# A change to a kernel

A Trainium2 kernel in Tile. Each change is traced through the code before it is run; then its result is given, and at the end why.

## The reference

~~~python
import jax, jax.numpy as jnp
from jax import lax
import numpy as np
D_MODEL = 1024
BATCH = 1
SEQ = 2048
DEPTH = 1
CHUNK = 64
Q_BLOCK = 2 * CHUNK
HEAD_DIM = 64
MIX_WIDTH = D_MODEL
RWKV_WIDTH = MIX_WIDTH // 2
SB_WIDTH = MIX_WIDTH - RWKV_WIDTH
RWKV_HEADS = RWKV_WIDTH // HEAD_DIM
SB_HEADS = SB_WIDTH // HEAD_DIM
DECAY_LORA = 64
AAA_LORA = 64
GATE_LORA = 128
D_FF = 4 * D_MODEL
RMS_EPS = 1e-5
GN_EPS = 64e-5
RWKV_COLS = 3 * RWKV_WIDTH + DECAY_LORA + AAA_LORA + GATE_LORA
SB_COLS = 3 * SB_WIDTH
IN_COLS = RWKV_COLS + SB_COLS
kernel_name = "hybrid_rwkv7_stickbreak_block"
def _rmsnorm(x, g):
    xf = x.astype(jnp.float32)
    y = xf * lax.rsqrt(jnp.mean(xf * xf, axis=-1, keepdims=True) + RMS_EPS)
    return (y * g.astype(jnp.float32)).astype(x.dtype)
def _token_shift(p):
    return jnp.pad(p[:, :-1], ((0, 0), (1, 0), (0, 0)))
def _rwkv7_time_mix(p, mu, w0, w_decay_up, a0, w_aaa_up, w_gate_up, k_k, k_a, r_k, gn_w, gn_b):
    B, T, _ = p.shape
    H, dh = RWKV_HEADS, HEAD_DIM
    p = p + mu * (_token_shift(p) - p)
    W = RWKV_WIDTH
    splits = [W, 2 * W, 3 * W, 3 * W + DECAY_LORA, 3 * W + DECAY_LORA + AAA_LORA]
    r, k, v, xw, xa, xg = jnp.split(p, splits, axis=-1)
    w = -jax.nn.softplus(-(w0 + jnp.tanh(xw) @ w_decay_up)) - 0.5
    a = jax.nn.sigmoid(a0 + xa @ w_aaa_up)
    g = jax.nn.sigmoid(xg) @ w_gate_up
    def heads(t):
        return t.reshape(B, T, H, dh).astype(jnp.float32)
    r, w, k, v, a = heads(r), heads(w), heads(k), heads(v), heads(a)
    kk = k * k_k.reshape(H, dh).astype(jnp.float32)
    kk = kk / jnp.maximum(jnp.sqrt(jnp.sum(kk * kk, axis=-1, keepdims=True)), 1e-12)
    k = k * (1.0 + (a - 1.0) * k_a.reshape(H, dh).astype(jnp.float32))
    decay = jnp.exp(-jnp.exp(w))
    def step(S, inp):
        r_t, d_t, k_t, v_t, a_t, b_t = inp
        sa = jnp.einsum('bhvk,bhk->bhv', S, a_t)
        S = S * d_t[:, :, None, :] + sa[..., None] * b_t[:, :, None, :] + v_t[..., None] * k_t[:, :, None, :]
        return S, jnp.einsum('bhvk,bhk->bhv', S, r_t)
    def seq_first(t):
        return jnp.swapaxes(t, 0, 1)
    S0 = jnp.zeros((B, H, dh, dh), jnp.float32)
    xs = (seq_first(r), seq_first(decay), seq_first(k), seq_first(v), seq_first(-kk), seq_first(kk * a))
    _, y = lax.scan(step, S0, xs)
    y = jnp.swapaxes(y, 0, 1)
    mean = jnp.mean(y, axis=-1, keepdims=True)
    var = jnp.mean(jnp.square(y - mean), axis=-1, keepdims=True)
    y = (y - mean) * lax.rsqrt(var + GN_EPS) * gn_w.reshape(H, dh).astype(jnp.float32) + gn_b.reshape(H, dh).astype(jnp.float32)
    bonus = jnp.sum(r * k * r_k.astype(jnp.float32), axis=-1, keepdims=True) * v
    out = (y + bonus).reshape(B, T, RWKV_WIDTH) * g.astype(jnp.float32)
    return out.astype(p.dtype)
def _stick_breaking_attention(p, sb_gain):
    B, T, _ = p.shape
    H, dh = SB_HEADS, HEAD_DIM
    q, k, v = jnp.split(p, 3, axis=-1)
    def to_heads(t):
        return t.reshape(B, T, H, dh).transpose(0, 2, 1, 3)
    q, k, v = to_heads(q), to_heads(k), to_heads(v)
    scale = HEAD_DIM ** -0.5
    outs = []
    for blk in range(T // Q_BLOCK):
        start = blk * Q_BLOCK
        end = start + Q_BLOCK
        z = jnp.einsum('bhqd,bhkd->bhqk', q[:, :, start:end], k[:, :, :end]).astype(jnp.float32) * scale
        causal = jnp.arange(end)[None, :] < (start + jnp.arange(Q_BLOCK))[:, None]
        log_beta = jax.nn.log_sigmoid(z)
        log_keep = jnp.where(causal, log_beta - z, 0.0)
        log_a = log_beta + lax.cumsum(log_keep, axis=3, reverse=True) - log_keep
        att = jnp.where(causal, jnp.exp(log_a), 0.0)
        outs.append(jnp.einsum('bhqk,bhkd->bhqd', att.astype(v.dtype), v[:, :, :end]))
    o = jnp.concatenate(outs, axis=2).transpose(0, 2, 1, 3).astype(jnp.float32)
    o = o * lax.rsqrt(jnp.mean(o * o, axis=-1, keepdims=True) + RMS_EPS) * sb_gain.reshape(H, dh).astype(jnp.float32)
    return o.reshape(B, T, SB_WIDTH).astype(p.dtype)
def setup_inputs(seed: int = 0) -> dict:
    key = jax.random.key(seed)
    ks = jax.random.split(key, 21)
    n = jax.random.normal
    f32 = jnp.float32
    return {
        "x": n(ks[0], (BATCH, SEQ, D_MODEL), f32),
        "ln1_g": 1.0 + 0.02 * n(ks[1], (DEPTH, D_MODEL), f32),
        "w_in": n(ks[2], (DEPTH, D_MODEL, IN_COLS), f32) * D_MODEL ** -0.5,
        "tok_mu": jax.random.uniform(ks[3], (DEPTH, RWKV_COLS), f32),
        "w0": jax.random.uniform(ks[4], (DEPTH, RWKV_WIDTH), f32, -6.0, -1.0),
        "w_decay_up": n(ks[5], (DEPTH, DECAY_LORA, RWKV_WIDTH), f32) * 0.5 * DECAY_LORA ** -0.5,
        "a0": 0.1 * n(ks[6], (DEPTH, RWKV_WIDTH), f32),
        "w_aaa_up": n(ks[7], (DEPTH, AAA_LORA, RWKV_WIDTH), f32) * 0.5 * AAA_LORA ** -0.5,
        "w_gate_up": n(ks[8], (DEPTH, GATE_LORA, RWKV_WIDTH), f32) * GATE_LORA ** -0.5,
        "k_k": 0.85 + 0.05 * n(ks[9], (DEPTH, RWKV_WIDTH), f32),
        "k_a": 1.0 + 0.05 * n(ks[10], (DEPTH, RWKV_WIDTH), f32),
        "r_k": 0.1 * n(ks[11], (DEPTH, RWKV_HEADS, HEAD_DIM), f32),
        "gn_w": 1.0 + 0.02 * n(ks[12], (DEPTH, RWKV_WIDTH), f32),
        "gn_b": 0.02 * n(ks[13], (DEPTH, RWKV_WIDTH), f32),
        "sb_gain": 1.0 + 0.02 * n(ks[14], (DEPTH, SB_WIDTH), f32),
        "w_out": n(ks[15], (DEPTH, MIX_WIDTH, D_MODEL), f32) * MIX_WIDTH ** -0.5,
        "ln2_g": 1.0 + 0.02 * n(ks[16], (DEPTH, D_MODEL), f32),
        "w_up": n(ks[17], (DEPTH, D_MODEL, D_FF), f32) * D_MODEL ** -0.5,
        "w_down": n(ks[18], (DEPTH, D_FF, D_MODEL), f32) * 0.5 * D_FF ** -0.5,
        "lnf_g": 1.0 + 0.02 * n(ks[19], (D_MODEL,), f32),
    }
def reference(x, ln1_g, w_in, tok_mu, w0, w_decay_up, a0, w_aaa_up, w_gate_up, k_k, k_a, r_k,
              gn_w, gn_b, sb_gain, w_out, ln2_g, w_up, w_down, lnf_g):
    for l in range(DEPTH):
        h = _rmsnorm(x, ln1_g[l])
        p = h @ w_in[l]
        y_rwkv = _rwkv7_time_mix(p[..., :RWKV_COLS], tok_mu[l], w0[l], w_decay_up[l], a0[l],
                                 w_aaa_up[l], w_gate_up[l], k_k[l], k_a[l], r_k[l], gn_w[l], gn_b[l])
        y_sb = _stick_breaking_attention(p[..., RWKV_COLS:], sb_gain[l])
        x = x + jnp.concatenate([y_rwkv, y_sb], axis=-1) @ w_out[l]
        h = _rmsnorm(x, ln2_g[l])
        x = x + jnp.square(jax.nn.relu(h @ w_up[l])) @ w_down[l]
    return _rmsnorm(x, lnf_g)
_first_inputs = setup_inputs
def setup_inputs(seed=0):
    import zlib
    import numpy as np
    out = dict(_first_inputs(seed))
    spreads = {}
    factors = {'ln1_g': 2.93,
     'w_decay_up': 8.0,
     'a0': 4.336,
     'k_k': 3.642,
     'k_a': 3.353,
     'gn_w': 8.0,
     'gn_b': 8.0,
     'sb_gain': 5.301,
     'ln2_g': 5.735,
     'lnf_g': 2.844}
    for name, (base, spread) in spreads.items():
        noise = np.random.default_rng([zlib.crc32(name.encode()), seed]).standard_normal(out[name].shape)
        drawn = base * np.exp(spread * noise) if base else spread * noise
        out[name] = __import__('jax').numpy.asarray(drawn.astype(out[name].dtype))
    for name, factor in factors.items():
        out[name] = (out[name] * factor).astype(out[name].dtype)
    return out
_narrow_inputs = setup_inputs
def setup_inputs(seed=0):
    out = dict(_narrow_inputs(seed))
    wider = {'k_k': 5.69, 'gn_w': 5.6, 'gn_b': 5.51, 'sb_gain': 5.52, 'lnf_g': 3.21}
    for name, times in wider.items():
        mean = out[name].mean()
        out[name] = (mean + times * (out[name] - mean)).astype(out[name].dtype)
    return out
_drawn_inputs = setup_inputs
def setup_inputs(seed=0):
    import zlib
    import numpy as np
    out = dict(_drawn_inputs(seed))
    spreads = {}
    factors = {}
    for name, (base, spread) in spreads.items():
        noise = np.random.default_rng([zlib.crc32(name.encode()), seed]).standard_normal(out[name].shape)
        drawn = base * np.exp(spread * noise) if base else spread * noise
        out[name] = __import__('jax').numpy.asarray(drawn.astype(out[name].dtype))
    for name, factor in factors.items():
        out[name] = (out[name] * factor).astype(out[name].dtype)
    return out
~~~

## The kernel

This version passes the check below. Parts that the changes do not touch are left out, as marked.

~~~python
from contextlib import ExitStack
import numpy as np
import concourse.bass as bass
import concourse.tile as tile
from concourse import mybir
from concourse.masks import make_identity
F32 = mybir.dt.float32
F32R = mybir.dt.float32r
BF16 = mybir.dt.bfloat16
AF = mybir.ActivationFunctionType
ALU = mybir.AluOpType
PS = bass.MemoryType.PSUM
T, D, FF = 2048, 1024, 4096
def split_w(nc,pool,tag,src,shape,name,bufs=2,hi_eng='act',fbufs=None):
    wf=pool.tile(shape,F32,tag=tag+"f",name=name+"f",bufs=fbufs or bufs)
    nc.sync.dma_start(out=wf,in_=src)
    hi=pool.tile(shape,F32R,tag=tag+"h",name=name+"h",bufs=bufs)
    lo=pool.tile(shape,F32R,tag=tag+"l",name=name+"l",bufs=bufs)
    if hi_eng=='act': nc.scalar.copy(hi,wf)
    else: nc.vector.tensor_copy(out=hi,in_=wf)
    nc.gpsimd.tensor_tensor(out=lo,in0=wf,in1=hi.bitcast(F32),op=ALU.subtract)
    return hi,lo
def mm3(nc,ps,lh,ll,rh,rl,first,last):
    nc.tensor.matmul(ps,lhsT=lh,rhs=rh,start=first,stop=False)
    nc.tensor.matmul(ps,lhsT=lh,rhs=rl,start=False,stop=False)
    nc.tensor.matmul(ps,lhsT=ll,rhs=rh,start=False,stop=last)
def rstd_of(nc,pool,ssq,n,eps,consts,name,shape=[128,1],rt=""):
    ms=pool.tile(shape,F32,tag="ms"+rt,name="ms"+name,bufs=4)
    nc.gpsimd.tensor_scalar(ms,ssq,1.0/n,eps,ALU.mult,ALU.add)
    rs=pool.tile(shape,F32,tag="rs"+rt,name="rs"+name,bufs=4)
    nc.gpsimd.tensor_tensor(out=rs,in0=ms,in1=consts['mhalf'][:,0:1].to_broadcast(shape) if shape[1]>1 else consts['mhalf'][:,0:1],op=ALU.pow)
    return rs
def norm_T(nc,pool,psT,xt,gb,hT,tt,consts,name,tag='tr',bufs=1,inplace=False,jtag='junk',jbufs=1,xn=None):
    junk=pool.tile([128,1024],BF16,tag=jtag,name="junk"+name,bufs=jbufs)
    ssq=pool.tile([128,1],F32,tag="ssq",name="ssq"+name,bufs=4)
    nc.scalar.activation(junk,xt,AF.Square,accum_out=ssq)
    rs=rstd_of(nc,pool,ssq,D,1e-5,consts,name,rt='x')
    if inplace: xn=xt
    elif xn is None: xn=pool.tile([128,1024],F32,tag="xn",name="xn"+name,bufs=bufs)
# ... lines 40 to 42 left out
    for g in range(2):
        ps=psT.tile([128,4,128],F32,tag=tag,name=f"tr{name}{g}",bufs=2)
# ... lines 45 to 53 left out
def stage3(tc,consts,x,ys,w_out,g2,w_up,w_down,gf,gnw,gnb,gaincol,out,x2d,VB=1):
    yd,vrd,bond,gd,sbd=ys
    nc=tc.nc; V=nc.vector; P=nc.gpsimd; A=nc.scalar; TE=nc.tensor
    with ExitStack() as ctx:
        rctx=ExitStack()
        rp=rctx.enter_context(tc.tile_pool(name="s3r",bufs=1,reuse_waits="tile",side="right"))
        wol=rp.tile([128,8,1024],F32R,name="wol")
        gnwb=rp.tile([128,512],F32,name="gnw"); gnbb=rp.tile([128,512],F32,name="gnb")
        nc.sync.dma_start(out=gnwb,in_=gnw.to_broadcast([128,512]))
        nc.sync.dma_start(out=gnbb,in_=gnb.to_broadcast([128,512]))
        sp0=ctx.enter_context(tc.tile_pool(name="s3",bufs=1,reuse_waits="tile"))
        pp=ctx.enter_context(tc.tile_pool(name="p3",bufs=1,reuse_waits="tile",space=PS))
        hTs={}; accs={}
        def mixed(gt,sp,rp):
            n=f"{gt}"; rows=slice(128*gt,128*gt+128)
            yt=rp.tile([128,1024],F32,tag="yin",name="y3_"+n,bufs=2)
            vt=rp.tile([128,512],F32,tag="vin",name="v3_"+n,bufs=VB)
            gt_=rp.tile([128,512],F32,tag="gin",name="g3_"+n,bufs=VB)
            bo=rp.tile([128,8],F32,tag="bin",name="b3_"+n,bufs=2)
# ... lines 73 to 76 left out
            m=rp.tile([128,8],F32,tag="gm",name="gm"+n,bufs=2)
# ... lines 78 to 80 left out
            s=rp.tile([128,16],F32,tag="gs",name="gs"+n,bufs=2)
            for k in (1,0):
                sq=rp.tile([128,8,64],F32,tag="gsq",name=f"gsq{n}{k}",bufs=1)
# ... lines 84 to 96 left out
        def prep(half,tt,sp,rp):
            gt=half*8+tt
            yt=mixed(gt,sp,rp)
            xt=rp.tile([128,1024],F32,tag="xin",name=f"x3_{gt}",bufs=2)
            nc.sync.dma_start(out=xt,in_=x[128*gt:128*gt+128])
            yh=sp.tile([128,8,128],F32R,tag="yh",name=f"yh{gt}",bufs=2)
            yl=sp.tile([128,8,128],F32R,tag="yl",name=f"yl{gt}",bufs=2)
            for g in range(2):
                ps=pp.tile([128,4,128],F32,tag="tr",name=f"ytr{gt}{g}",bufs=2)
# ... lines 106 to 110 left out
        def outproj(half,tt,wo,ready):
            gt=half*8+tt; yh,yl,xt=ready
            dst=xt if half else accs[0][tt]
            pss=[pp.tile([128,512],F32,tag="dn",name=f"op{gt}{n}",bufs=3) for n in range(2)]
            for n,kt in [(n,kt) for n in range(2) for kt in range(8)]:
                mm3(nc,pss[n],yh[:,kt],yl[:,kt],wo[0][n][:,kt],wo[1][:,kt,512*n:512*n+512],kt==0,kt==7)
            for n in range(2):
                V.tensor_tensor(out=dst[:,512*n:512*n+512],in0=pss[n],in1=xt[:,512*n:512*n+512],op=ALU.add)
            if half==1: nc.sync.dma_start(out=x2d[128*tt:128*tt+128],in_=dst)
        g2b=sp0.tile([128,1024],F32,name="g2b"); nc.sync.dma_start(out=g2b,in_=g2.to_broadcast([128,1024]))
        def new_h(half,b):
            hTs[half,b]=[sp0.tile([128,8,512],F32R,tag=f"hT{b}{k}",name=f"hT{half}{b}{k}") for k in range(2)]
        def up(half,c,sp):
            gs=[]; ws=[]
            for f in range(2):
                ft=2*c+f
                gs.append([sp.tile([128,1024],F32R,tag=f"g{k}{f}",name=f"g{k}{half}{ft}",bufs=2) for k in "hl"])
                ws.append(split_w(nc,mw,"wu",w_up[ft],[128,8,128],f"wu{half}{ft}"))
            for f,b in ([(0,0),(1,0),(0,1),(1,1)] if c==0 else [(0,0),(0,1),(1,0),(1,1)]):
                wh,wl=ws[f]; gh,gl=gs[f]; n=f"{half}{2*c+f}{b}"; bl=slice(512*b,512*b+512)
                hT=hTs[half,b]
                ps=pp.tile([128,512],F32,tag="up",name="up"+n,bufs=3)
                for kt in range(8):
                    mm3(nc,ps,wh[:,kt],wl[:,kt],hT[0][:,kt],hT[1][:,kt],kt==0,kt==7)
                r=sp.tile([128,512],F32,tag="r",name="r"+n,bufs=2)
                A.activation(r,ps,AF.Relu)
                A.activation(gh[:,bl],r,AF.Square)
                m=sp.tile([128,512],F32,tag="m",name="m"+n,bufs=2)
# ... lines 139 to 141 left out
        def down(half,c,gs,sp,after=None):
            ws=[split_w(nc,sp,"wd",w_down[128*(2*c+f):128*(2*c+f)+128],[128,1024],f"wd{half}{2*c+f}",hi_eng='dve') for f in range(2)]
            for tt in range(8):
                for n in range(2):
                    ps=pp.tile([128,512],F32,tag="dn",name=f"dn{half}{c}{tt}{n}",bufs=3)
                    for f in range(2):
                        gh,gl=gs[f]; wh,wl=ws[f]
                        mm3(nc,ps,gh[:,128*tt:128*tt+128],gl[:,128*tt:128*tt+128],wh[:,512*n:512*n+512],wl[:,512*n:512*n+512],f==0,f==1)
                    a=accs[half][tt][:,512*n:512*n+512]
                    V.tensor_tensor(out=a,in0=a,in1=ps,op=ALU.add)
                if after: after(tt)
        def final(half,tt,sp):
            a=accs[half][tt]
            o=sp.tile([128,1024],F32,tag="xn",name=f"fo{half}{tt}",bufs=2)
            ssq=sp.tile([128,1],F32,tag="ssq",name=f"fssq{half}{tt}",bufs=4)
            A.activation(o,a,AF.Square,accum_out=ssq)
            rs=rstd_of(nc,sp,ssq,D,1e-5,consts,f"f{half}{tt}")
            V.scalar_tensor_tensor(out=o,in0=a,scalar=rs,in1=gfb,op0=ALU.mult,op1=ALU.mult)
            nc.sync.dma_start(out=out[1024*half+128*tt:1024*half+128*tt+128],in_=o)
        accs[0]=[sp0.tile([128,1024],F32,tag=f"acc{i}",name=f"acc0_{i}") for i in range(8)]
        mw=ctx.enter_context(tc.tile_pool(name="s3u",bufs=1,reuse_waits="tile"))
        with tc.tile_pool(name="s3w",bufs=1,reuse_waits="tile") as wp:
            new_h(0,0)
            wo=[[sp0.tile([128,8,512],F32R,tag=f"hT1{n}",name=f"wo{n}") for n in range(2)],None]
            wo[1]=wol
            for n,k in [(n,k) for n in range(2) for k in range(4)]:
                sl=slice(512*n,512*n+512); ks=slice(2*k,2*k+2)
                src=rp.tile([128,2,512],F32,tag="xin",name=f"wor{n}{k}",bufs=2)
# ... lines 170 to 179 left out
            def norm2(tt):
                if tt==4: new_h(0,1)
                norm_T(nc,wp,pp,accs[0][tt],g2b,hTs[0,tt//4],tt%4,consts,f"m0{tt}",xn=rp.tile([128,1024],F32,tag="xin",name=f"xnm0{tt}",bufs=2) if tt>4 else None)
# ... lines 183 to 190 left out
        gfb=ctx.enter_context(tc.tile_pool(name="s3g",bufs=1,reuse_waits="tile",side="right")).tile([128,1024],F32,name="gfb"); nc.sync.dma_start(out=gfb,in_=gf.to_broadcast([128,1024]))
        with tc.tile_pool(name="s3m",bufs=1,reuse_waits="tile") as mp:
            for c in range(16):
                gs=up(0,c,mp)
                if c==15:
                    for b in range(2):
                        new_h(1,b)
                        for tt in range(4):
                            xt=mp.tile([128,1024],F32,tag="xn",name=f"x2r{b}{tt}",bufs=2)
# ... lines 200 to 202 left out
            accs[1]=[sp0.tile([128,1024],F32,tag=f"acc{i}",name=f"acc1_{i}") for i in range(8)]
# ... lines 204 to 207 left out
def mk_consts(tc,cp):
    nc=tc.nc
    c={}
    c['ident']=cp.tile([128,128],F32,name="ident"); make_identity(nc,c['ident'])
    c['mhalf']=cp.tile([128,1],F32,name="mhalf"); nc.gpsimd.memset(c['mhalf'],-0.5)
    return c
def make_hT(nc,pool,pp,x,g1col,hT,b,consts):
    for tt in range(4):
        gt=4*b+tt
        xt=pool.tile([128,1024],F32,tag="xin",name=f"x1_{gt}",bufs=2)
        nc.sync.dma_start(out=xt,in_=x[128*gt:128*gt+128])
        norm_T(nc,pool,pp,xt,g1col,hT,tt,consts,f"i{gt}")
def inproj(nc,sp,pp,w_in,ct,hT,name,hi_eng='act',bufs=1,fb=1):
    wh,wl=split_w(nc,sp,"w",w_in[ct],[128,8,128],f"w{name}",bufs=2,hi_eng=hi_eng,fbufs=fb)
    ps=pp.tile([128,512],F32,tag="mm",name=f"ip{name}",bufs=bufs)
    for kt in range(8):
        mm3(nc,ps,wh[:,kt],wl[:,kt],hT[0][:,kt],hT[1][:,kt],kt==0,kt==7)
    return ps
def stage2(tc,consts,kd,qd,vd,sbd,cfg=None):
# ... lines 227 to 229 left out
    with ExitStack() as ctx:
        sp=ctx.enter_context(tc.tile_pool(name="s2",bufs=1,reuse_waits="tile"))
        pz=ctx.enter_context(tc.tile_pool(name="p2z",bufs=1,reuse_waits="tile",space=PS))
        pp=ctx.enter_context(tc.tile_pool(name="p2",bufs=1,reuse_waits="tile",space=PS,side="right"))
        NS=g['NS']
        ss=[]
        def loadq(h,p):
            Q=sp.tile([128,2,256],F32R,tag="Q",name=f"Q{h}{p}",bufs=g['QB'])
            for i in range(2):
                nc.sync.dma_start(out=Q[64*i:64*i+64].bitcast(F32),in_=qd[h][:,:,256*p:256*p+256].rearrange("k d t -> d k t"))
            return Q
        cnt=[0,0]
        def load(hp):
            r=[]
            for j in range(2):
                h=2*hp+j
                K=sp.tile([128,2048],F32R,tag="K",name=f"K{h}",bufs=3)
                V=sp.tile([128,16,128],F32R,tag="V",name=f"V{h}",bufs=3)
                nc.sync.dma_start(out=K.bitcast(F32),in_=kd[h].rearrange("k d t -> (k d) t"))
                nc.sync.dma_start(out=V.bitcast(F32).rearrange('p t (k d) -> p t k d',k=2),in_=vd[hp][:,:,j])
                r.append((K,V))
            return r
        def attend(h,p,K,V,ots):
            Q=loadq(h,p)
            if not ss:
                for i in range(NS):
                    ss.append(sp.tile([128,1025],F32,name=f"keep{i}"))
# ... lines 257 to 262 left out
            for j in range(npiece-1,-1,-1):
                atts=[]
                for i in range(2):
# ... lines 266 to 268 left out
                    z=pz.tile([128,1024],F32,tag="z",name=f"z{n}{j}{i}",bufs=2)
# ... lines 270 to 278 left out
                    ga=sp.tile([128,1024],F32,tag="ga",name=f"ga{n}{j}{i}",bufs=g['GA'])
                    A.activation(ga[:,o:],z[:,:W],AF.Sigmoid,scale=0.125)
                    E=sp.tile([128,1025],F32,tag="E",name=f"E{n}{j}{i}",bufs=g['E'])
# ... lines 282 to 289 left out
            OT=pp.tile([128,256],F32,tag="OT",name="OT"+n,bufs=1)
            first=True
            for j,atts in allatts:
# ... lines 293 to 297 left out
                for gi,grp in enumerate(groups):
                    tr=pp.tile([128,2,256],F32,tag="tr",name=f"tr{n}{j}{gi}",bufs=3)
# ... lines 300 to 307 left out
                    th=sp.tile([128,2,256],F32R,tag="th",name=f"th{n}{j}{gi}",bufs=g["TH"])
                    tl=sp.tile([128,2,256],F32R,tag="tl",name=f"tl{n}{j}{gi}",bufs=g.get("TL",g["TH"]))
                    cnt[1]+=1
                    if g['hi'][cnt[1]%len(g['hi'])]: V_.tensor_copy(out=th[sl],in_=tr[sl])
                    else: A.copy(th[sl],tr[sl])
                    V_.tensor_tensor(out=tl[sl],in0=tr[sl],in1=th[sl].bitcast(F32),op=ALU.subtract)
                    for k,kt in enumerate(grp):
                        q0=128 if alone else 0
                        end=(kt==0)
                        TE.matmul(OT[:,q0:],lhsT=V[:,kt,:],rhs=th[:,k,q0:],start=first,stop=False,skip_group_check=True)
                        first=False
                        TE.matmul(OT[0:64,q0:],lhsT=V[:,kt,0:64],rhs=tl[:,k,q0:],start=False,stop=end,skip_group_check=True)
            V_.tensor_copy(out=ots[:,h%2],in_=OT)
        def finish(hp,p,ots):
            n=f"{hp}{p}"
            o=pp.tile([128,2,2,64],F32,tag="OT",name="o"+n,bufs=1)
            for i in range(2):
                for j in range(2):
                    TE.matmul(o[:,i,j],lhsT=ots[:,j,128*i:128*i+128],rhs=consts['ii'],start=True,stop=True)
            osb=sp.tile([128,2,128],F32,tag="osb",name="osb"+n,bufs=g["SB"])
            V_.tensor_copy(out=osb,in_=o.rearrange("p i j d -> p i (j d)"))
            nc.sync.dma_start(out=sbd[256*p:256*p+256,128*hp:128*hp+128].rearrange("(i p) d -> p i d",i=2),in_=osb)
        todo=[]
        def step():
            gen,fin=todo.pop(0)
            for _ in gen: pass
            if fin: finish(*fin)
        for hp in range(4):
            kvq=load(hp)
            for p in (range(8) if hp%2 else range(7,-1,-1)):
                ots=sp.tile([128,2,256],F32,tag="ots",name=f"ots{hp}{p}",bufs=g["OB"])
                for j in range(2):
                    gen=attend(2*hp+j,p,*kvq[j],ots)
                    next(gen)
                    todo.append((gen,(hp,p,ots) if j else None))
                    if len(todo)>g['lead']: step()
        while todo: step()
def sb_consts(tc,cp,c):
    nc=tc.nc
    c['identr']=cp.tile([128,128],F32R,name="identr"); nc.vector.tensor_copy(out=c['identr'],in_=c['ident'])
    m=cp.tile([128,128],F32R,name="cmask"); c['cmask']=m
    nc.gpsimd.memset(m.bitcast(F32),0.0)
    nc.gpsimd.affine_select(m,m.bitcast(F32),pattern=[[-1,128]],base=0,channel_multiplier=1,compare_op=ALU.is_gt,fill=-1e30)
    c['ii']=cp.tile([128,64],F32,name="ii"); nc.vector.tensor_tensor(out=c['ii'],in0=c['ident'][:,0:64],in1=c['ident'][:,64:128],op=ALU.add)
def w_in_layout(w): return np.ascontiguousarray(w.reshape(8,128,26,128).transpose(2,1,0,3))
C_DEC=float(np.exp(-0.5))
def rw_consts(tc,cp,c,smalls,wd,wa):
    nc=tc.nc
    sm=cp.tile([128,34],F32,name="smalls"); nc.sync.dma_start(out=sm,in_=smalls[:,0:34])
    c['mu']=sm[:,0:14]
    c['omu']=cp.tile([128,14],F32,name="omu"); nc.vector.tensor_scalar(c['omu'],sm[:,0:14],-1.0,1.0,ALU.mult,ALU.add)
    hv=cp.tile([128,16],F32,name="halves"); nc.vector.tensor_scalar_mul(hv,sm[:,14:30],0.5)
    c['w0h']=hv[:,0:4]; c['a0h']=hv[:,4:8]; c['kkh']=hv[:,8:12]; c['kah']=hv[:,12:16]; c['kk']=sm[:,22:26]
    c['kar']=cp.tile([128,4],F32,name="kar"); nc.vector.tensor_scalar(c['kar'],hv[:,12:16],-1.0,1.0,ALU.mult,ALU.add)
    c['sel']=cp.tile([128,2],F32,name="sel"); nc.vector.memset(c['sel'],0.0)
    nc.vector.memset(c['sel'][0:64,0:1],1.0); nc.vector.memset(c['sel'][64:128,1:2],1.0)
    c['selrk']=cp.tile([128,4,2],F32,name="selrk")
    for pr in range(4): nc.vector.tensor_scalar_mul(c['selrk'][:,pr],c['sel'],sm[:,30+pr:31+pr])
    c['wda']=cp.tile([128,512],F32,name="wda")
    nc.sync.dma_start(out=c['wda'][0:64],in_=wd); nc.sync.dma_start(out=c['wda'][64:128],in_=wa)
    c['smask']=cp.tile([128,256],F32,name="smask"); nc.vector.memset(c['smask'],1.0); nc.vector.memset(c['smask'].rearrange("p (c t) -> p c t",t=64)[:,:,0:1],0.0)
    for e in range(2):
        m=cp.tile([128,2,64],F32,name=f"pm{e}"); nc.gpsimd.memset(m,1.0)
        rc=0 if e==0 else 1
        for rows in range(2):
            for col in range(2):
                op=ALU.is_ge if col==rc else ALU.is_gt
                v=m[64*rows:64*rows+64,col]
                nc.gpsimd.affine_select(v,v,pattern=[[1,64]],base=0,channel_multiplier=-1,compare_op=op,fill=0.0)
        c[f'pm{e}']=m.rearrange('p h t -> p (h t)')
    c['rnb']=[]
    for i in range(3):
        r=cp.tile([128,4,2],F32,name=f"rnb{i}"); nc.vector.memset(r,1.0); c['rnb'].append(r)
    c['last']=cp.tile([128,14],F32,name="last"); nc.vector.memset(c['last'],0.0)
def inproj_h(nc,sp,pp,w_in,ct,hT,name,bufs=2,fb=2,WB=(2,2,2),c_hp=None):
    ps=pp.tile([128,512],F32,tag="mm",name=f"ip{name}",bufs=bufs)
    for hv in range(2):
        wf=sp.tile([128,4,128],F32,tag="wf",name=f"wf{name}{hv}",bufs=WB[0])
        nc.sync.dma_start(out=wf,in_=w_in[ct][:,4*hv:4*hv+4])
        wl=sp.tile([128,4,128],F32R,tag="wl",name=f"wl{name}{hv}",bufs=WB[2])
        wh=sp.tile([128,4,128],F32R,tag="wh",name=f"wh{name}{hv}",bufs=WB[1])
        with (c_hp or ExitStack)():
            nc.scalar.copy(wh,wf)
            nc.gpsimd.tensor_tensor(out=wl,in0=wf,in1=wh.bitcast(F32),op=ALU.subtract)
        for k in range(4):
            kt=4*hv+k
            mm3(nc,ps,wh[:,k],wl[:,k],hT[0][:,kt],hT[1][:,kt],kt==0,kt==7)
    return ps
def sb_proj(nc,sp,pp,w_in,kd,qd,vd,b,hT,c,pairs,inproj,tb=2):
    for pr in pairs:
        n=f"{b}{pr}"
        for ct,dst in ((18,kd),(14,qd)):
            ps=inproj(nc,sp,pp,w_in,ct+pr,hT,f"s{ct}"+n,bufs=tb)
            hi=sp.tile([128,512],F32R,tag="stg",name=f"hi{ct}"+n,bufs=c["SB"]); lo=sp.tile([128,512],F32R,tag="stg",name=f"lo{ct}"+n,bufs=c["SB"])
            with c['hp']():
                nc.scalar.copy(hi,ps)
                nc.vector.tensor_tensor(out=lo,in0=ps,in1=hi.bitcast(F32),op=ALU.subtract)
            for k,t in ((0,hi),(1,lo)):
                nc.sync.dma_start(out=dst[2*pr:2*pr+2,k,:,512*b:512*b+512],in_=t.bitcast(F32))
        ps=inproj(nc,sp,pp,w_in,22+pr,hT,"sv"+n,bufs=tb)
        vt=sp.tile([128,512],F32,tag="stg",name="vt"+n,bufs=c["SB"])
        with c['hp'](): nc.scalar.copy(vt,ps)
        ps=pp.tile([128,4,2,64],F32,tag="mm",name="vT"+n,bufs=tb)
        for tt in range(4):
            nc.tensor.transpose(ps[:,tt],vt[:,128*tt:128*tt+128],c['ident'])
        hi=sp.tile([128,512],F32R,tag="stg",name="vhi"+n,bufs=c["SB"]); lo=sp.tile([128,512],F32R,tag="stg",name="vlo"+n,bufs=c["SB"])
        pf=ps.rearrange("p t j d -> p (t j d)")
        with c['hp']():
            nc.scalar.copy(hi,pf)
            nc.vector.tensor_tensor(out=lo,in0=pf,in1=hi.bitcast(F32),op=ALU.subtract)
        for k,t in ((0,hi),(1,lo)):
            nc.sync.dma_start(out=vd[pr][:,4*b:4*b+4,:,k],in_=t.bitcast(F32).rearrange("p (t j d) -> p t j d",j=2,d=64))
def stage1(tc,c,x,w_in,kd,qd,vd,scr,yd,vrd,bond,gd,wg,g1,NH=8,NC=16,TB=1,WB=(2,2,2),SBP=(0,1,2,3),SB=5,LB=1,HP=800,ORD='0sgh1xy',ASE='a',YB=1):
    nc=tc.nc; V=nc.vector; A=nc.scalar; P=nc.gpsimd; TE=nc.tensor
    with ExitStack() as late:
        early=ExitStack()
        pool=lambda st,name,**k: st.enter_context(tc.tile_pool(name=name,bufs=1,reuse_waits="tile",**k))
# ... lines 425 to 427 left out
        S=c1q.tile([128,4,128],F32,name="S"); V.memset(S,0.0)
        hp=lambda: tc.high_priority(offset=HP) if HP else ExitStack()
        c['hp']=hp; c['SB']=SB
        def t512(tag,name,bufs=1,dt=F32): return sp.tile([128,512],dt,tag=tag,name=name,bufs=bufs)
        def t256(tag,name,bufs=TB): return sp.tile([128,256],F32,tag=tag,name=name,bufs=bufs)
        def shifted(ct,hT,n,tag,bufs,halves=False):
            ps=inproj_h(nc,sp,pp,w_in,ct,hT,n,WB=WB,c_hp=hp)
            with hp():
              pm=sp.tile([128,513],F32,tag="pm",name="pm"+n,bufs=2)
              P.tensor_copy(out=pm[:,0:1],in_=c['last'][:,ct:ct+1])
              A.activation(pm[:,1:513],ps,AF.Copy,scale=c['mu'][:,ct:ct+1])
              P.tensor_copy(out=c['last'][:,ct:ct+1],in_=pm[:,512:513])
              r=[]
              w=256 if halves else 512
              for i in range(512//w):
                o=sp.tile([128,w],F32,tag=tag,name=f"{tag}{n}{i}",bufs=bufs)
                V.scalar_tensor_tensor(out=o,in0=ps[:,w*i:w*i+w],scalar=c['omu'][:,ct:ct+1],in1=pm[:,w*i:w*i+w],op0=ALU.mult,op1=ALU.add)
                r.append(o)
            return r if halves else r[0]
        ucnt=[0]
        def unit(b,hf,pr,rkv,LW,DC):
            n=f"{b}{hf}{pr}"
            rnb=c['rnb'][ucnt[0]%3]; ucnt[0]+=1
            tk=slice(256*hf,256*hf+256)
            rs,ks,vs=(t[hf] for t in rkv)
            u=pp.tile([128,256],F32,tag="t",name="u"+n,bufs=2)
            a=pp.tile([128,256],F32,tag="t",name="a"+n,bufs=2)
            TE.matmul(u,lhsT=c['wda'][0:64,128*pr:128*pr+128],rhs=LW[0:64,tk],start=True,stop=True)
            TE.matmul(a,lhsT=c['wda'][64:128,128*pr:128*pr+128],rhs=LW[64:128,tk],start=True,stop=True)
            sg=t256("sg","sg"+n); A.activation(sg,u,AF.Tanh,scale=0.5,bias=c['w0h'][:,pr:pr+1])
            V.tensor_scalar(sg,sg,0.5,0.5,ALU.mult,ALU.add)
            ta=t256("ta","ta"+n); A.activation(ta,a,AF.Tanh,scale=0.5,bias=c['a0h'][:,pr:pr+1])
            V.tensor_tensor_scan(sg,c['smask'],sg,0.0,ALU.mult,ALU.add)
            Dt=sp.tile([128,4,65],F32,tag="Dt",name="Dt"+n,bufs=TB)
# ... lines 462 to 464 left out
            Di=sg; A.activation(Di,sg,AF.Exp,scale=C_DEC)
            sq=t256("sq","sq"+n,1); A.activation(sq,ks,AF.Square,scale=c['kk'][:,pr:pr+1])
            st=pp.tile([128,4,2],F32,tag="t",name="st"+n,bufs=2)
            for ch in range(4):
                ab=64 if ch%2==0 else 0
                TE.matmul(st[ab:ab+64,ch],lhsT=sq[:,64*ch:64*ch+64],rhs=c['sel'],start=True,stop=True)
            for e in range(2):
                ab=64 if e==0 else 0
                V.tensor_scalar_max(rnb[ab:ab+64,e::2],st[ab:ab+64,e::2],1e-24)
                V.reciprocal(rnb[ab:ab+64,e::2],rnb[ab:ab+64,e::2])
            km=t256("km","km"+n); V.tensor_scalar(km,ta,c['kah'][:,pr:pr+1],c['kar'][:,pr:pr+1],ALU.mult,ALU.add)
            V.tensor_tensor(out=km,in0=km,in1=ks,op=ALU.mult)
            kkh=ks; P.tensor_scalar(kkh,ks,c['kkh'][:,pr:pr+1],1.0,ALU.mult,ALU.mult)
            V.scalar_tensor_tensor(out=ta,in0=ta,scalar=1.0,in1=kkh,op0=ALU.add,op1=ALU.mult)
            AR=cqs[hf].tile([128,2,4,64],F32,tag="AR",name="AR"+n,bufs=NH//2)
            BK=sp.tile([128,2,4,64],F32,tag="BK",name="BK"+n,bufs=2)
            v4=lambda t: t.rearrange("p (c e t) -> p c e t",e=2,t=64)
            D4=Dt.rearrange("p (c e) t -> p c e t",e=2)
            V.tensor_tensor(out=AR[:,:,0:4:3],in0=v4(rs),in1=D4[:,:,:,1:65],op=ALU.mult)
            rk=rs; P.tensor_tensor(out=rk,in0=rs,in1=km,op=ALU.mult)
            V.scalar_tensor_tensor(out=AR[:,:,1:3],in0=v4(kkh),scalar=-2.0,in1=D4[:,:,:,0:64],op0=ALU.mult,op1=ALU.mult)
            V.tensor_tensor(out=BK[:,:,0:4:3],in0=v4(km),in1=v4(Di),op=ALU.mult)
            P.tensor_tensor(out=BK[:,:,1:3],in0=v4(ta),in1=v4(Di),op=ALU.mult)
            return rs,vs,rk,AR,BK,rnb
        def unit2(b,hf,pr,first,UV,DC,bon):
            n=f"{b}{hf}{pr}"
            rs,vs,rk,AR,BK,rnb=first
            vt=pp.tile([128,2,128],F32,tag="t",name="vt"+n,bufs=2)
            for i in range(2):
                TE.transpose(vt[:,i],vs[:,128*i:128*i+128],c['ident'])
            for cc in range(2):
                for e in range(2):
                    A.copy(UV[cc][64*e:64*e+64,e,2*pr:2*pr+2],vt[64*e:64*e+64,cc])
            bt=pp.tile([128,2,2],F32,tag="t",name="bt"+n,bufs=2)
            for i in range(2):
                TE.matmul(bt[:,i],lhsT=rk[:,128*i:128*i+128],rhs=c['selrk'][:,pr],start=True,stop=True)
            A.copy(bon[:,:,2*pr:2*pr+2],bt)
            P1=[cqs[hf].tile([128,2,2,128],F32,tag="P1",name=f"P1{n}{cc}",bufs=NC//2) for cc in range(2)]
            p1=[pp.tile([128,4,128],F32,tag="t",name=f"p1{n}{j}",bufs=2) for j in range(2)]
            for ch in range(4):
                for j in range(2):
                    TE.matmul(p1[j][:,ch],lhsT=BK[64*j:64*j+64,ch//2,2*(ch%2):2*(ch%2)+2],rhs=AR[64*j:64*j+64,ch//2,2*(ch%2):2*(ch%2)+2],start=True,stop=True)
            for ch in range(4):
                for j in range(2):
                    V.scalar_tensor_tensor(out=P1[ch//2][:,ch%2,j],in0=p1[j][:,ch],scalar=rnb[:,ch,j:j+1],in1=c[f'pm{ch%2}'],op0=ALU.mult,op1=ALU.mult)
            AS=sp.tile([128,2,2,32],F32,tag="AS",name="AS"+n,bufs=1)
            for cc in range(2):
                for e in range(2):
                    ab=64 if e==0 else 0
                    for q in range(2):
                        o=ab+32*q
                        (P.tensor_copy if ASE=='p' else A.copy)(out=AS[o:o+32,cc],in_=P1[cc][o:o+32,e,:,o:o+32])
            nc.sync.dma_start(out=scr['A'][b][hf][pr].rearrange("c p t -> p c t"),in_=AS.rearrange("p c j t -> p (c j) t"))
            bsv=BK.rearrange("p c (e h) t -> p (c e) (h t)",e=2); BS=BK.rearrange("p c (e h) t -> p (c e) h t",e=2)
            P.tensor_tensor(out=bsv,in0=bsv,in1=DC[:,:,pr:pr+1].to_broadcast([128,4,128]),op=ALU.mult)
            bk=pp.tile([128,4,128],F32,tag="t",name="bk"+n,bufs=2)
            for ch in range(4):
                TE.transpose(bk[:,ch],BS[:,ch],c['ident'])
            BT=[cqs[hf].tile([128,2,2,64],F32,tag="BT",name=f"BT{n}{cc}",bufs=NC//2) for cc in range(2)]
            for cc in range(2):
                V.tensor_tensor(out=BT[cc].rearrange("p c j d -> p (c j) d"),in0=bk[:,2*cc:2*cc+2].rearrange("p c (j d) -> p (c j) d",j=2),in1=rnb[:,2*cc:2*cc+2].rearrange("p c j -> p (c j)").unsqueeze(2).to_broadcast([128,4,64]),op=ALU.mult)
            return AR,BT,P1
        def solve(b,hf):
            n=f"{b}{hf}"
            Am=cqs[0].tile([128,32,32],F32,tag="Am",name="Am"+n,bufs=1)
            for k in range(2):
                nc.sync.dma_start(out=Am[64*k:64*k+64],in_=scr['A'][b][hf].rearrange("r c (b i) t -> (r c b) i t",i=32))
            X=cqs[0].tile([128,16,32],F32,tag="Xs",name="Xs"+n,bufs=1)
            P.memset(X,0.0)
            xf=X.rearrange("p j t -> p (j t)")
            for k in range(2): P.memset(xf[64*k:64*k+64,16*k:512:33],1.0)
            tm=cqs[0].tile([128,16,32],F32,tag="tm",name="tm"+n,bufs=1)
# ... lines 537 to 540 left out
            for k in range(2):
                nc.sync.dma_start(out=scr['X'][b][hf].rearrange("r c (b j) t -> (r c b) j t",j=32)[:,16*k:16*k+16],in_=X[64*k:64*k+64])
            XT=c1q.tile([128,4,4,32],F32,tag="XT",name="XT"+n,bufs=2)
            nc.sync.dma_start(out=XT.rearrange("p r c t -> p (r c) t"),in_=scr['X'][b][hf].rearrange("r c p t -> p (r c) t"))
            return XT
        def chain(b,hf,units,UV,XT,DC,bon):
            for ch in range(4):
                n=f"{b}{hf}{ch}"; e=ch%2; cc=ch//2
                ab=64 if e==0 else 0; vb=64-ab
                cr=vb; ca=ab
                if e==0:
                    W=pc.tile([128,8,64],F32,tag="ws",name="W"+n,bufs=1)
                    for h in range(8):
                        for e2 in range(2):
                            a2=64-64*e2; v2=64-a2
                            TE.matmul(W[a2:a2+64,h],lhsT=units[h//2][2][cc][v2:v2+64,e2,h%2,a2:a2+64],rhs=UV[cc][v2:v2+64,e2,h],start=True,stop=True)
                    Ws=c1q.tile([128,8,64],F32,tag="Ws",name="Ws"+n,bufs=1)
                    A.copy(Ws,W)
                X=pc.tile([128,4,2,64],F32,tag="X",name="Xp"+n,bufs=2)
                for r in range(4):
                    TE.matmul(X[:,r],lhsT=units[r][0][:,cc,2*e:2*e+2],rhs=S[:,r],start=r==0,stop=False,skip_group_check=True)
                SD=c1q.tile([128,4,64],F32,tag="SD",name="SD"+n,bufs=1)
                for j in range(2):
                    P.tensor_tensor(out=SD[64*j:64*j+64],in0=S[64*j:64*j+64,:,64*j:64*j+64],in1=DC[64*j:64*j+64,ch].unsqueeze(2).to_broadcast([64,4,64]),op=ALU.mult)
                R=c1q.tile([128,8,64],F32,tag="R",name="R"+n,bufs=1)
                X=X.rearrange("p r j d -> p (r j) d")
                Up=pc.tile([128,8,64],F32,tag="U",name="Up"+n,bufs=1)
                for q in range(2):
                    o=ab+32*q
                    if q:
                        for h in range(8):
                            P1=units[h//2][2]
                            TE.matmul(X[o:o+32,h],lhsT=P1[cc][ab:ab+32,e,h%2,ca+32:ca+64],rhs=UV[cc][ab:ab+32,e,h],start=False,stop=False,skip_group_check=True)
                    V.tensor_tensor(out=R[o:o+32],in0=X[o:o+32],in1=Ws[o:o+32],op=ALU.add)
                    for h in range(8):
                        TE.matmul(Up[o:o+32,h],lhsT=XT[o:o+32,h//2,2*cc+h%2],rhs=R[o:o+32,h],start=True,stop=True,skip_group_check=True)
                    A.copy(UV[cc][o:o+32,e],Up[o:o+32])
                Sp=pc.tile([128,4,64],F32,tag="ws",name="Sp"+n,bufs=1)
                for h in range(8):
                    j=h%2; BT=units[h//2][1]
                    TE.matmul(Sp[64*j:64*j+64,h//2],lhsT=BT[cc][:,e,j],rhs=UV[cc][:,e,h],start=h<2,stop=True,skip_group_check=True)
                for j in range(2):
                    V.tensor_tensor(out=S[64*j:64*j+64,:,64*j:64*j+64],in0=SD[64*j:64*j+64],in1=Sp[64*j:64*j+64],op=ALU.add)
                for h in range(8):
                    P1=units[h//2][2]
                    TE.matmul(X[vb:vb+64,h],lhsT=P1[cc][:,e,h%2,cr:cr+64],rhs=UV[cc][:,e,h],start=False,stop=h==7,skip_group_check=True)
                if e==0: ysb=c1q.tile([128,8,64],F32,tag="ysb",name="ysb"+n,bufs=YB)
                A.copy(ysb[vb:vb+64],X[vb:vb+64])
                if e:
                    t0=512*b+256*hf+128*cc
                    nc.sync.dma_start(out=yd[t0:t0+128],in_=ysb.rearrange("p h d -> p (h d)"))
                    for k in range(2):
                        nc.sync.dma_start(out=vrd[t0+64*k:t0+64*k+64],in_=UV[cc][64*k:64*k+64,k].rearrange("p h d -> p (h d)"))
                    nc.sync.dma_start(out=bond[t0:t0+128],in_=bon[:,cc])
        g1b=sp.tile([128,1024],F32,name="g1b"); nc.sync.dma_start(out=g1b,in_=g1.to_broadcast([128,1024]))
        def make_h(b):
            hT=[sp.tile([128,8,512],F32R,tag=f"hT{k}",name=f"hT{b}{k}",bufs=1) for k in range(2)]
            for tt in range(4):
                gt=4*b+tt; tk=slice(128*tt,128*tt+128); xs=[]
                ssq=sp.tile([128,2],F32,tag="ssq",name=f"ssq{gt}",bufs=4)
                for g in range(2):
                    xt=t512("stg",f"x1_{gt}{g}",SB); xs.append(xt)
                    nc.sync.dma_start(out=xt,in_=x[128*gt:128*gt+128,512*g:512*g+512])
                    with hp():
                        junk=sp.tile([128,512],BF16,tag="junk",name=f"junk{gt}{g}",bufs=1)
                        A.activation(junk,xt,AF.Square,accum_out=ssq[:,g:g+1])
                with hp():
                    rs=sp.tile([128,1],F32,tag="rsx",name=f"rs{gt}",bufs=4)
                    P.tensor_tensor(out=rs,in0=ssq[:,0:1],in1=ssq[:,1:2],op=ALU.add)
                    P.tensor_scalar(rs,rs,1.0/D,1e-5,ALU.mult,ALU.add)
                    P.tensor_tensor(out=rs,in0=rs,in1=c['mhalf'],op=ALU.pow)
                    for g in range(2):
                        V.scalar_tensor_tensor(out=xs[g],in0=xs[g],scalar=rs,in1=g1b[:,512*g:512*g+512],op0=ALU.mult,op1=ALU.mult)
                        ps=pp.tile([128,4,128],F32,tag="mm",name=f"tri{gt}{g}",bufs=2)
                        for j in range(4): TE.transpose(ps[:,j],xs[g][:,128*j:128*j+128],c['ident'])
                        hi=hT[0][:,4*g:4*g+4,tk]
                        A.copy(hi,ps)
                        V.tensor_tensor(out=hT[1][:,4*g:4*g+4,tk],in0=ps,in1=hi.bitcast(F32),op=ALU.subtract)
            return hT
        def lora(b,hT):
            LW=shifted(12,hT,f"w{b}","LW",LB)
            A.activation(LW[0:64],LW[0:64],AF.Tanh)
            return LW
        def pair(b,hT,pr):
            return (shifted(pr,hT,f"r{b}{pr}","rr",8,True),shifted(4+pr,hT,f"k{b}{pr}","kk",8,True),shifted(8+pr,hT,f"v{b}{pr}","vv",8,True))
        def gate(b,hT):
            GT=shifted(13,hT,f"g{b}","stg",SB)
            A.activation(GT,GT,AF.Tanh,scale=0.5)
            P.tensor_scalar(GT,GT,0.5,0.5,ALU.mult,ALU.add)
            wgs=t512("stg",f"wg{b}",SB); nc.sync.dma_start(out=wgs,in_=wg)
            for tt in range(4):
                g=pp.tile([128,512],F32,tag="mm",name=f"g{b}{tt}",bufs=2)
                TE.matmul(g,lhsT=GT[:,128*tt:128*tt+128],rhs=wgs,start=True,stop=True)
                gs=t512("stg",f"gs{b}{tt}",SB)
                A.copy(gs,g)
                nc.sync.dma_start(out=gd[512*b+128*tt:512*b+128*tt+128],in_=gs)
        sbp=lambda b,hT: sb_proj(nc,sp,pp,w_in,kd,qd,vd,b,hT,c,SBP,lambda *a,**k: inproj_h(*a,WB=WB,c_hp=hp,**k))
        sbpp=lambda b,hT,pr: sb_proj(nc,sp,pp,w_in,kd,qd,vd,b,hT,c,pr,lambda *a,**k: inproj_h(*a,WB=WB,c_hp=hp,**k))
        def half(b,hf,LW,rkv,hT=None):
            DC=c1q.tile([128,4,4],F32,tag="DC",name=f"DC{b}{hf}",bufs=2)
            bon=c1q.tile([128,2,8],F32,tag="bon",name=f"bon{b}{hf}",bufs=2)
            UV=[cqs[hf].tile([128,2,8,64],F32,tag="UV",name=f"UV{b}{hf}{cc}",bufs=2) for cc in range(2)]
            fs=[]; us=[]
            for pr in range(5):
                if pr<4:
                    if hf==0: rkv.append(pair(b,hT,pr))
                    fs.append(unit(b,hf,pr,rkv[pr],LW,DC))
                if pr>0: us.append(unit2(b,hf,pr-1,fs[pr-1],UV,DC,bon))
            XT=solve(b,hf)
            return lambda: chain(b,hf,us,UV,XT,DC,bon)
        nh=make_h(0)
        for b in range(4):
            hT=nh
            LW=lora(b,hT); rkv=[]; st={}
            def do(k):
                if k=='0': st['c0']=half(b,0,LW,rkv,hT)
                elif k=='1': st['c1']=half(b,1,LW,rkv)
                elif k=='g': gate(b,hT)
                elif k=='s': sbp(b,hT)
                elif k in 'abcd': sbpp(b,hT,('abcd'.index(k),))
                elif k=='h': st['h']=make_h(b+1) if b<3 else None
                elif k=='x': st['c0']()
                elif k=='y':
                    if b==3: early.close()
                    st['c1']()
            for k in ORD: do(k)
            nh=st['h']
def hybrid_block(tc, x, smalls, w_in, wd, wa, wg, g1, g2, gnw, gnb, w_out, w_up, w_down, gf, out):
    nc = tc.nc
    with ExitStack() as ctx:
        cp = ctx.enter_context(tc.tile_pool(name="c", bufs=1))
        dp = ctx.enter_context(tc.tile_pool(name="dr", bufs=1, space=bass.MemoryType.DRAM))
        c = mk_consts(tc, cp)
        dram = lambda name, shape: dp.tile(shape, F32, name=name)
        kd, qd = dram("kd", [8, 2, 64, T]), dram("qd", [8, 2, 64, T])
        vd = [dram(f"vd{h}", [128, 16, 2, 2, 64]) for h in range(4)]
        scr = {k: [[dram(f"scr{k}{b}{h}", [4, 4, 128, 32]) for h in range(2)] for b in range(4)] for k in "AX"}
        yd, vrd, gd, sbd = (dram(n, [T, 512]) for n in ("yd", "vrd", "gd", "sbd"))
        bond = dram("bond", [T, 8])
        x2d = dram("x2d", [T // 2, D])
        sb_consts(tc, cp, c)
        c["gain"] = cp.tile([128, 4], F32, name="gain")
        nc.sync.dma_start(out=c["gain"], in_=smalls[:, 34:38])
        with tc.tile_pool(name="c1", bufs=1, reuse_waits="tile") as c1:
            rw_consts(tc, c1, c, smalls, wd, wa)
            stage1(tc, c, x, w_in, kd, qd, vd, scr, yd, vrd, bond, gd, wg, g1)
        stage2(tc, c, kd, qd, vd, sbd)
        stage3(tc, c, x, (yd, vrd, bond, gd, sbd), w_out, g2, w_up, w_down, gf, gnw, gnb, c["gain"], out, x2d)
def columns(a):
    return np.asarray(a).reshape(-1, 128).T
def by_column_tile(w):
    k, n = w.shape
    return np.ascontiguousarray(w.reshape(k // 128, 128, n // 128, 128).transpose(2, 1, 0, 3))
def kernel(**inputs):
    import concourse.bacc as bacc
    from concourse.bass_utils import run_bass_kernel_spmd
    i = {k: np.asarray(v) for k, v in inputs.items()}
    arrays = {
        "x": i["x"][0],
        "smalls": np.concatenate([columns(i[k]) for k in ("tok_mu", "w0", "a0", "k_k", "k_a", "r_k", "sb_gain")], axis=1),
        "w_in": by_column_tile(i["w_in"][0]),
        "wd": i["w_decay_up"][0],
        "wa": i["w_aaa_up"][0],
        "wg": i["w_gate_up"][0],
        "gnw": i["gn_w"],
        "gnb": i["gn_b"],
        "w_out": i["w_out"][0],
        "w_up": by_column_tile(i["w_up"][0]),
        "w_down": i["w_down"][0],
        "g1": i["ln1_g"],
        "g2": i["ln2_g"],
        "gf": i["lnf_g"].reshape(1, -1),
# ... lines 713 to 715 left out
    args = {k: nc.dram_tensor(k, a.shape, mybir.dt.from_np(a.dtype), kind="ExternalInput").ap() for k, a in arrays.items()}
    args["out"] = nc.dram_tensor("out", (T, D), F32, kind="ExternalOutput").ap()
    with tile.TileContext(nc, schedule_with_timeline_sim=True) as tc:
        hybrid_block(tc, **args)
    r = run_bass_kernel_spmd(nc, [arrays], core_ids=[0])
    return r.results[0]["out"].reshape(1, T, D)
~~~

## The check

Each version is built for the chip and then run in the instruction-level simulator with its race detector on. The run must end, and the outputs must be finite and agree with the reference within bounds. A version can fail by a data race, a semaphore race, a deadlock, NaN or inf, wrong values, a read of memory that it has not written, or a refusal by the build. The simulator fills memory that was never written with NaN and refuses most reads of bytes that still belong to an earlier tile. Tile gives a tile its slot at its first write; tiles of one tag take their slots in the order in which the code first writes them, while other ready work may be reordered; a deadlock over slots is found when the kernel is built. The race detector takes semaphore waits and drains, with what follows from them, as order. Queue order serves between TensorE's matmuls and transposes, except in the row-tile case below; on another engine it does not order a compute instruction's write after an earlier compute instruction's read, whatever the distance. It also counts as data races, when nothing orders them, two engines on one PSUM bank and 32-partition quadrant, reads included; two matmuls from different row tiles of one tiling mode into one bank and quadrant; and two Pool instructions in which different Q7 cores both read or both write the same 16 partitions, the cores being counted from each operand's start partition. A wait on an engine's compute instruction covers its earlier compute instructions. Most reads of SBUF or PSUM bytes last written under another tensor's name are refused, padding included.

## Change 1, to the kernel above

~~~diff
--- before.py
+++ after.py
@@ -417,7 +417,7 @@
             nc.vector.tensor_tensor(out=lo,in0=pf,in1=hi.bitcast(F32),op=ALU.subtract)
         for k,t in ((0,hi),(1,lo)):
             nc.sync.dma_start(out=vd[pr][:,4*b:4*b+4,:,k],in_=t.bitcast(F32).rearrange("p (t j d) -> p t j d",j=2,d=64))
-def stage1(tc,c,x,w_in,kd,qd,vd,scr,yd,vrd,bond,gd,wg,g1,NH=8,NC=16,TB=1,WB=(2,2,2),SBP=(0,1,2,3),SB=5,LB=1,HP=800,ORD='0sgh1xy',ASE='a',YB=1):
+def stage1(tc,c,x,w_in,kd,qd,vd,scr,yd,vrd,bond,gd,wg,g1,NH=8,NC=16,TB=1,WB=(2,2,2),SBP=(0,1,2,3),SB=5,LB=1,HP=800,ORD="01gsxhy",HH=800,ASE='a',YB=1):
     nc=tc.nc; V=nc.vector; A=nc.scalar; P=nc.gpsimd; TE=nc.tensor
     with ExitStack() as late:
         early=ExitStack()
@@ -449,7 +449,7 @@
             n=f"{b}{hf}{pr}"
             rnb=c['rnb'][ucnt[0]%3]; ucnt[0]+=1
             tk=slice(256*hf,256*hf+256)
-            rs,ks,vs=(t[hf] for t in rkv)
+            rs,ks,vs=(t[:,tk] for t in rkv)
             u=pp.tile([128,256],F32,tag="t",name="u"+n,bufs=2)
             a=pp.tile([128,256],F32,tag="t",name="a"+n,bufs=2)
             TE.matmul(u,lhsT=c['wda'][0:64,128*pr:128*pr+128],rhs=LW[0:64,tk],start=True,stop=True)
@@ -599,12 +599,12 @@
                 gt=4*b+tt; tk=slice(128*tt,128*tt+128); xs=[]
                 ssq=sp.tile([128,2],F32,tag="ssq",name=f"ssq{gt}",bufs=4)
                 for g in range(2):
-                    xt=t512("stg",f"x1_{gt}{g}",SB); xs.append(xt)
+                    xt=t512("rr" if tt<2 else "kk",f"x1_{gt}{g}",4); xs.append(xt)
                     nc.sync.dma_start(out=xt,in_=x[128*gt:128*gt+128,512*g:512*g+512])
-                    with hp():
+                    with tc.high_priority(offset=HH):
                         junk=sp.tile([128,512],BF16,tag="junk",name=f"junk{gt}{g}",bufs=1)
                         A.activation(junk,xt,AF.Square,accum_out=ssq[:,g:g+1])
-                with hp():
+                with tc.high_priority(offset=HH):
                     rs=sp.tile([128,1],F32,tag="rsx",name=f"rs{gt}",bufs=4)
                     P.tensor_tensor(out=rs,in0=ssq[:,0:1],in1=ssq[:,1:2],op=ALU.add)
                     P.tensor_scalar(rs,rs,1.0/D,1e-5,ALU.mult,ALU.add)
@@ -622,7 +622,7 @@
             A.activation(LW[0:64],LW[0:64],AF.Tanh)
             return LW
         def pair(b,hT,pr):
-            return (shifted(pr,hT,f"r{b}{pr}","rr",8,True),shifted(4+pr,hT,f"k{b}{pr}","kk",8,True),shifted(8+pr,hT,f"v{b}{pr}","vv",8,True))
+            return (shifted(pr,hT,f"r{b}{pr}","rr",4),shifted(4+pr,hT,f"k{b}{pr}","kk",4),shifted(8+pr,hT,f"v{b}{pr}","vv",4))
         def gate(b,hT):
             GT=shifted(13,hT,f"g{b}","stg",SB)
             A.activation(GT,GT,AF.Tanh,scale=0.5)
~~~

### Trace

1. The diff, in order.
- Signature: `ORD` goes from '0sgh1xy' to "01gsxhy"; a new `HH=800`. This touches the emission order of half 1, gate, sb_proj, make_h and chain 0.
- `unit`: `rs,ks,vs` become column slices `t[:,tk]` instead of list entries `t[hf]`.
- `make_h`: `xt` leaves tag "stg" for "rr" (tt<2) or "kk" (tt 2,3), with 4 buffers. Two `hp()` contexts become `tc.high_priority(offset=HH)`.
- `pair`: `halves` is dropped, so `shifted` makes one [128,512] tile per call, 4 buffers in each of tags rr, kk and vv.

2. Space. Each of the three tags held 8 slots of [128,256] F32, which is 8×1024 = 8192 bytes per partition. It now holds 4×2048 = 8192. `make_h` asks for the same shape and the same count of 4, so tag sizing agrees. "stg" stays at 5 slots because gate and sb_proj still use it. There is no growth.

3. `shifted` with `halves=False`: w=512, one trip, `o` is [128,512], in0 `ps[:,0:512]`, in1 `pm[:,0:512]`, and `r[0]` is returned. ps is one 2 KiB bank with 512 columns, and pm has 513. VectorE has one PSUM tensor input and one SBUF tensor input, within the Trainium skill's limit of one PSUM tensor input per VectorE instruction (PSUM page). `lora` takes the same path.

4. Slices in `unit`. For hf=0, tk is 0:256; for hf=1, it is 256:512. `rkv[pr]` is a tuple of three tiles, so the generator yields three APs of [128,256]. `v4(rs)` splits a unit-stride 256 into c=2, e=2, t=64. `vs[:,128*i:128*i+128]` reaches columns 0..255 of the slice. `LW[0:64,tk]` uses the same tokens, so pairing is preserved.

5. Do the in-place writes of half 0 spoil half 1? `kkh=ks` and `rk=rs` overwrite their slice only: columns 0:256 in half 0, and 256:512 in half 1. `sq` reads `ks` before `kkh` is written, and AR reads `rs` before `rk`, within the same slice. The other slice still holds `shifted` output, written over all 512 columns. Should dependencies be tracked more coarsely than columns, the result is extra waits pointing backward in code order, which cannot form a cycle.

6. Slots of rr, run by hand. make_h(0): tt=0,g=0; 0,1; 1,0; 1,1 fill four rr slots, and tt 2,3 fill four kk. Block 0 pairs pr=0..3 then need four rr slots. The x1 readers (Square, the in-place multiply, the transposes) are all emitted inside make_h(0). Half 1 reuses the same `rkv` without allocating. At 'h', x1_4.. need rr and kk slots: is any reader of a block-0 rr or kk tile emitted later? Half 1's `unit` and `unit2` precede 'h' in "01gsxhy", and `chain` receives (AR,BT,P1) but never rk. All readers come earlier. The old order, with 'h' before '1', would not have satisfied this; both parts changed together. At b=3, 'h' makes nothing.

7. Other single-buffer tiles under the new order. hT0/hT1 have one buffer: readers lora, pairs in '0', 'g' and 's' all precede 'h'. LW has one buffer: half 1's matmuls precede the next lora. XT has 2: solve(b,0) and solve(b,1) both precede 'x', as before, and the next solve follows 'y'. DC and bon have 2 slots, one per half. UV has 2 per `cqs[hf]`, AR 4 and P1 8 per half, filled by four units each. Am, Xs and tm have one, and the two solves follow each other with their readers inside solve. Parts of solve and the pool lines are left out.

8. rnb rotation: unit pr writes index ucnt%3, and unit2 pr−1 follows. At the half boundary unit2(3) of half 0 precedes unit 0 of half 1; with three tensors the live ones differ.

9. Priority: HH=800 equals HP, so the context is the same call. Could early-scheduled make_h work steal "mm" banks from sb_proj? First writes of one tag keep code order, and `chain` takes its PSUM from `pc`, so no cycle appears.

10. `early.close()` at b=3 still sits after 'x' and before chain 1, with 0, 1, g and s emitted. `c['last']` is still updated once per ct and block, in block order.

11. The weighing: no step yields a fault. The riskiest new access is the x1 DMA into rr/kk slots at 'h'; it is closed by '1' preceding 'h' and by chain receiving AR, BT and P1 but never rk. Residual doubt lies in the elided pool lines and the scheduler. A pass is forecast.

Verdict before the run: it passes the check (chance of passing: 91 in 100).

### Result

The version passed the check.

## Why change 1 passed

A near version gave wrong values:

~~~text
output 0 (1, 2048, 1024): relative error 1.462e-01 (under 2e-2 is asked for); farthest at (0, 0, 635): -6.296062469482422 for 4.715982913970947
~~~

From that version to this one:

~~~diff
--- before.py
+++ after.py
@@ -418,5 +418,5 @@
         for k,t in ((0,hi),(1,lo)):
             nc.sync.dma_start(out=vd[pr][:,4*b:4*b+4,:,k],in_=t.bitcast(F32).rearrange("p (t j d) -> p t j d",j=2,d=64))
-def stage1(tc,c,x,w_in,kd,qd,vd,scr,yd,vrd,bond,gd,wg,g1,NH=8,NC=16,TB=1,WB=(2,2,2),SBP=(0,1,2,3),SB=5,LB=1,HP=800,ORD='0sgh1yx',ASE='a',YB=1):
+def stage1(tc,c,x,w_in,kd,qd,vd,scr,yd,vrd,bond,gd,wg,g1,NH=8,NC=16,TB=1,WB=(2,2,2),SBP=(0,1,2,3),SB=5,LB=1,HP=800,ORD="01gsxhy",HH=800,ASE='a',YB=1):
     nc=tc.nc; V=nc.vector; A=nc.scalar; P=nc.gpsimd; TE=nc.tensor
     with ExitStack() as late:
@@ -450,5 +450,5 @@
             rnb=c['rnb'][ucnt[0]%3]; ucnt[0]+=1
             tk=slice(256*hf,256*hf+256)
-            rs,ks,vs=(t[hf] for t in rkv)
+            rs,ks,vs=(t[:,tk] for t in rkv)
             u=pp.tile([128,256],F32,tag="t",name="u"+n,bufs=2)
             a=pp.tile([128,256],F32,tag="t",name="a"+n,bufs=2)
@@ -600,10 +600,10 @@
                 ssq=sp.tile([128,2],F32,tag="ssq",name=f"ssq{gt}",bufs=4)
                 for g in range(2):
-                    xt=t512("stg",f"x1_{gt}{g}",SB); xs.append(xt)
+                    xt=t512("rr" if tt<2 else "kk",f"x1_{gt}{g}",4); xs.append(xt)
                     nc.sync.dma_start(out=xt,in_=x[128*gt:128*gt+128,512*g:512*g+512])
-                    with hp():
+                    with tc.high_priority(offset=HH):
                         junk=sp.tile([128,512],BF16,tag="junk",name=f"junk{gt}{g}",bufs=1)
                         A.activation(junk,xt,AF.Square,accum_out=ssq[:,g:g+1])
-                with hp():
+                with tc.high_priority(offset=HH):
                     rs=sp.tile([128,1],F32,tag="rsx",name=f"rs{gt}",bufs=4)
                     P.tensor_tensor(out=rs,in0=ssq[:,0:1],in1=ssq[:,1:2],op=ALU.add)
@@ -623,5 +623,5 @@
             return LW
         def pair(b,hT,pr):
-            return (shifted(pr,hT,f"r{b}{pr}","rr",8,True),shifted(4+pr,hT,f"k{b}{pr}","kk",8,True),shifted(8+pr,hT,f"v{b}{pr}","vv",8,True))
+            return (shifted(pr,hT,f"r{b}{pr}","rr",4),shifted(4+pr,hT,f"k{b}{pr}","kk",4),shifted(8+pr,hT,f"v{b}{pr}","vv",4))
         def gate(b,hT):
             GT=shifted(13,hT,f"g{b}","stg",SB)
~~~

The change could most easily have broken at the order of the two chains. `S` is one tile, cleared once by `V.memset(S,0.0)`. Each `chain` reads it (`rhs=S[:,r]`) and updates it in place (`in0=SD[...],in1=Sp[...]`), so the recurrence follows emission order. `ORD="01gsxhy"` puts 'x' (`st['c0']`, tokens 512b to 512b+255) before 'y' (`st['c1']`, the next 256), as the reference scan requires.

The near version has `ORD='0sgh1yx'`: chain 1 runs first. In block 0 it starts from zero state instead of the state after token 255, and chain 0 then starts from the state left by tokens 256 to 511. Token 0 should start from zeros. The message puts the farthest element at (0, 0, 635), token 0, with -6.296 for 4.716, and reports values rather than a race: Tile ordered the accesses to `S`, only in the wrong sequence. The rule comes from the code and the reference scan.

Moving '1' ahead of 'h' serves the four rr and kk slots. `rkv` tiles serve both halves, so their last readers are in half 1, and with '1' ahead of 'h' they precede the new block's `make_h` tiles in code order. The slices `t[:,tk]` select the same 256 tokens that `t[hf]` did.

The trace in hindsight. The forecast was right, but no step stated the dependence that the near version broke. Step 6 decided the trace's pass: "All readers come earlier" holds, since '1' precedes 'h' and `chain` gets only `us`, UV, XT, DC and bon. Step 10 notes 'x' before chain 1, but for `early.close()` and not for the state `S`. Step 2's sums recount: 8×1024 and 4×2048 are both 8192 bytes. Steps 7 and 10 lean on left-out lines of solve and of the pools, and step 9 on slot order under priority; the pass settles those doubts for this build and simulator run. A chip run: not run.

To carry over. When an order string re-sequences phases, check any state tile that the phases update in place: the phases must still come in recurrence order. Check too that the last reader of a shared slot precedes its next tenant in code order, or at least depends neither on that tenant nor on work behind it.
